# A change to a kernel

A Trainium2 kernel in Tile for eight cores. Each change is traced through the code before it is run; then its result is given, and at the end why.

## The reference

~~~python
import math
import jax, jax.numpy as jnp
from jax import lax
import numpy as np
D_MODEL = 2048
BATCH = 1
SEQ = 1024
DEPTH = 1
HEAD_DIM = 64
N_Q_HEADS = D_MODEL // 128
N_KV_HEADS = 4
Q_PER_KV = N_Q_HEADS // N_KV_HEADS
ATTN_W = N_Q_HEADS * HEAD_DIM
KV_W = N_KV_HEADS * HEAD_DIM
WINDOW = 128
BLOCK = 128
SSM_W = D_MODEL // 2
GROUP = 16
N_GROUPS = SSM_W // GROUP
STATE = 64
IN_SIZES = (ATTN_W, KV_W, KV_W, ATTN_W, SSM_W, SSM_W, D_MODEL, D_MODEL)
IN_W = sum(IN_SIZES)
NORM_EPS = 1e-6
kernel_name = "hybrid_swa_sink_s5_gated_merge"
def rms_norm(x, w):
    xf = x.astype(jnp.float32)
    y = xf * lax.rsqrt(jnp.mean(xf * xf, axis=-1, keepdims=True) + NORM_EPS)
    return (y * w.astype(jnp.float32)).astype(x.dtype)
def sliding_window_attention(q, k, v, sinks):
    b, l = q.shape[0], q.shape[1]
    nb = l // BLOCK
    qb = q.reshape(b, nb, BLOCK, N_KV_HEADS, Q_PER_KV, HEAD_DIM)
    kb = k.reshape(b, nb, BLOCK, N_KV_HEADS, HEAD_DIM)
    vb = v.reshape(b, nb, BLOCK, N_KV_HEADS, HEAD_DIM)
    k_prev = jnp.concatenate([jnp.zeros_like(kb[:, :1]), kb[:, :-1]], axis=1)
    v_prev = jnp.concatenate([jnp.zeros_like(vb[:, :1]), vb[:, :-1]], axis=1)
    kk = jnp.concatenate([k_prev, kb], axis=2)
    vv = jnp.concatenate([v_prev, vb], axis=2)
    scale = 1.0 / math.sqrt(HEAD_DIM)
    scores = jnp.einsum('bnqgrd,bnsgd->bngrqs', qb, kk).astype(jnp.float32) * scale
    q_loc = jnp.arange(BLOCK)[:, None] + BLOCK
    k_loc = jnp.arange(2 * BLOCK)[None, :]
    diff = q_loc - k_loc
    k_abs = (jnp.arange(nb)[:, None, None] - 1) * BLOCK + k_loc[None]
    valid = (diff >= 0)[None] & (diff < WINDOW)[None] & (k_abs >= 0)
    scores = jnp.where(valid[None, :, None, None], scores, -1e30)
    sink = jnp.broadcast_to(
        sinks.astype(jnp.float32).reshape(1, 1, N_KV_HEADS, Q_PER_KV, 1, 1),
        scores.shape[:-1] + (1,))
    probs = jax.nn.softmax(jnp.concatenate([scores, sink], axis=-1), axis=-1)[..., :-1]
    out = jnp.einsum('bngrqs,bnsgd->bnqgrd', probs.astype(v.dtype), vv)
    return out.reshape(b, l, ATTN_W)
def s5_ssm(u, A_re, A_im, log_dt, B_re, B_im, C_re, C_im, D_skip):
    dt = jnp.exp(log_dt)[:, None]
    mag = jnp.exp(dt * A_re)
    ab_re = mag * jnp.cos(dt * A_im)
    ab_im = mag * jnp.sin(dt * A_im)
    num_re = ab_re - 1.0
    num_im = ab_im
    den = A_re * A_re + A_im * A_im
    cf_re = (num_re * A_re + num_im * A_im) / den
    cf_im = (num_im * A_re - num_re * A_im) / den
    bu_re = jnp.einsum('blgh,gph->blgp', u, B_re)
    bu_im = jnp.einsum('blgh,gph->blgp', u, B_im)
    b_re = cf_re * bu_re - cf_im * bu_im
    b_im = cf_re * bu_im + cf_im * bu_re
    a_re = jnp.broadcast_to(ab_re, b_re.shape)
    a_im = jnp.broadcast_to(ab_im, b_im.shape)
    def combine(e1, e2):
        a1r, a1i, b1r, b1i = e1
        a2r, a2i, b2r, b2i = e2
        return (a2r * a1r - a2i * a1i,
                a2r * a1i + a2i * a1r,
                a2r * b1r - a2i * b1i + b2r,
                a2r * b1i + a2i * b1r + b2i)
    _, _, s_re, s_im = lax.associative_scan(combine, (a_re, a_im, b_re, b_im), axis=1)
    y = (jnp.einsum('blgp,ghp->blgh', s_re, C_re)
         - jnp.einsum('blgp,ghp->blgh', s_im, C_im)
         + D_skip * u)
    return y
def setup_float32(seed: int = 0) -> dict:
    key = jax.random.key(0)
    ks = jax.random.split(key, 20)
    f32 = jnp.float32
    n = jnp.arange(STATE, dtype=f32)
    x = jax.random.normal(ks[0], (BATCH, SEQ, D_MODEL), f32)
    norm_w = 1.0 + 0.02 * jax.random.normal(ks[1], (D_MODEL,), f32)
    w_in = jax.random.normal(ks[2], (D_MODEL, IN_W), f32) * D_MODEL ** -0.5
    q_norm_w = 1.0 + 0.02 * jax.random.normal(ks[3], (HEAD_DIM,), f32)
    k_norm_w = 1.0 + 0.02 * jax.random.normal(ks[4], (HEAD_DIM,), f32)
    sinks = jax.random.normal(ks[5], (N_Q_HEADS,), f32)
    w_attn_proj = jax.random.normal(ks[6], (ATTN_W, D_MODEL), f32) * ATTN_W ** -0.5
    A_re = -0.5 + 0.01 * jax.random.normal(ks[7], (N_GROUPS, STATE), f32)
    A_im = math.pi * n[None, :] + 0.01 * jax.random.normal(ks[8], (N_GROUPS, STATE), f32)
    log_dt = jax.random.uniform(ks[9], (N_GROUPS,), f32, math.log(1e-3), math.log(1e-1))
    b_scale = (2.0 * GROUP) ** -0.5
    B_re = jax.random.normal(ks[10], (N_GROUPS, STATE, GROUP), f32) * b_scale
    B_im = jax.random.normal(ks[11], (N_GROUPS, STATE, GROUP), f32) * b_scale
    c_scale = (2.0 * STATE) ** -0.5
    C_re = jax.random.normal(ks[12], (N_GROUPS, GROUP, STATE), f32) * c_scale
    C_im = jax.random.normal(ks[13], (N_GROUPS, GROUP, STATE), f32) * c_scale
    D_skip = jax.random.normal(ks[14], (N_GROUPS, GROUP), f32)
    w_glu = jax.random.normal(ks[15], (SSM_W, 2 * SSM_W), f32) * SSM_W ** -0.5
    b_glu = 0.01 * jax.random.normal(ks[16], (2 * SSM_W,), f32)
    w_ssm_proj = jax.random.normal(ks[17], (SSM_W, D_MODEL), f32) * SSM_W ** -0.5
    w_out = jax.random.normal(ks[18], (D_MODEL, D_MODEL), f32) * D_MODEL ** -0.5
    return {"x": x, "norm_w": norm_w, "w_in": w_in, "q_norm_w": q_norm_w,
            "k_norm_w": k_norm_w, "sinks": sinks, "w_attn_proj": w_attn_proj,
            "A_re": A_re, "A_im": A_im, "log_dt": log_dt, "B_re": B_re, "B_im": B_im,
            "C_re": C_re, "C_im": C_im, "D_skip": D_skip, "w_glu": w_glu,
            "b_glu": b_glu, "w_ssm_proj": w_ssm_proj, "w_out": w_out}
def reference_float32(x, norm_w, w_in, q_norm_w, k_norm_w, sinks, w_attn_proj, A_re, A_im,
              log_dt, B_re, B_im, C_re, C_im, D_skip, w_glu, b_glu, w_ssm_proj, w_out):
    b, l, _ = x.shape
    split_pts = list(np.cumsum(IN_SIZES)[:-1])
    f32 = jnp.float32
    for _layer in range(DEPTH):
        h = rms_norm(x, norm_w)
        proj = h @ w_in
        q, k, v, a_gate, u, z, g_a, g_s = jnp.split(proj, split_pts, axis=-1)
        q = rms_norm(q.reshape(b, l, N_Q_HEADS, HEAD_DIM), q_norm_w)
        k = rms_norm(k.reshape(b, l, N_KV_HEADS, HEAD_DIM), k_norm_w)
        v = v.reshape(b, l, N_KV_HEADS, HEAD_DIM)
        attn = sliding_window_attention(q, k, v, sinks)
        y_a = (attn * jax.nn.silu(a_gate)) @ w_attn_proj
        u_g = u.reshape(b, l, N_GROUPS, GROUP).astype(f32)
        y_ssm = s5_ssm(u_g, A_re.astype(f32), A_im.astype(f32), log_dt.astype(f32),
                       B_re.astype(f32), B_im.astype(f32), C_re.astype(f32),
                       C_im.astype(f32), D_skip.astype(f32))
        y_ssm = jax.nn.gelu(y_ssm.reshape(b, l, SSM_W)).astype(x.dtype)
        glu_a, glu_b = jnp.split(y_ssm @ w_glu + b_glu, 2, axis=-1)
        y_s = (glu_a * jax.nn.sigmoid(glu_b) * jax.nn.silu(z)) @ w_ssm_proj
        merged = jax.nn.sigmoid(g_a) * y_a + jax.nn.sigmoid(g_s) * y_s
        x = x + merged @ w_out
    return x
_drawn_inputs = setup_float32
def setup_float32(seed=0):
    import zlib
    import numpy as np
    out = dict(_drawn_inputs(seed))
    spreads = {}
    factors = {'norm_w': 8.0,
     'q_norm_w': 8.0,
     'k_norm_w': 8.0,
     'sinks': 120.986,
     'A_re': 64.0,
     'A_im': 64.0,
     'log_dt': 64.0,
     'B_re': 64.0,
     'B_im': 64.0,
     'C_re': 64.0,
     'C_im': 64.0,
     'b_glu': 56.206}
    for name, (base, spread) in spreads.items():
        noise = np.random.default_rng([zlib.crc32(name.encode()), seed]).standard_normal(out[name].shape)
        drawn = base * np.exp(spread * noise) if base else spread * noise
        out[name] = __import__('jax').numpy.asarray(drawn.astype(out[name].dtype))
    for name, factor in factors.items():
        out[name] = (out[name] * factor).astype(out[name].dtype)
    return out
def setup_inputs():
    return {k: jnp.asarray(v).astype(jnp.bfloat16) for k, v in setup_float32(0).items()}
def reference(**inputs):
    out = reference_float32(**{k: v.astype(jnp.float32) for k, v in inputs.items()})
    return jax.tree.map(lambda v: v.astype(jnp.bfloat16), out)
~~~

## The kernel

This version passes the check below. Parts that the changes do not touch are left out, as marked.

~~~python
import math
from concourse import mybir
import concourse.bass as bass
from concourse.replica_groups import PhysicalAddress, get_dma_mask_from_physical, logical_to_physical_core_id
BF = mybir.dt.bfloat16
F32 = mybir.dt.float32
AF = mybir.ActivationFunctionType
ALU = mybir.AluOpType
AX = mybir.AxisListType
MAGIC = 12582912.0
TURN = 6.283185
PIECES = [(0, 2), (2, 2), (4, 4), (8, 4), (12, 4)]
GROUPS = [list(range(8))]
SEGS = [(0, 256), (256, 256), (512, 200), (712, 184), (896, 128)]
def input_shard_spec():
    r = ("core_a", "core_b", "hbm")
    return {
        "x": (None, r, None),
        "A_re": (r, None), "A_im": (r, None), "log_dt": (r,),
        "B_re": (r, None, None), "B_im": (r, None, None),
        "C_re": (r, None, None), "C_im": (r, None, None),
        "D_skip": (r, None), "sinks": (r,),
        "w_attn_proj": (None, r), "w_ssm_proj": (None, r),
    }
def kernel(tc, ins, outs):
    nc = tc.nc
    V, A, G, T = nc.vector, nc.scalar, nc.gpsimd, nc.tensor
    out = outs[0].rearrange("o t d -> (o t) d")
    x = ins["x"].rearrange("o t d -> (o t) d")
    w_in = ins["w_in"].rearrange("(k p) n -> p k n", p=128)
    w_glu = ins["w_glu"].rearrange("(k p) n -> p k n", p=128)
    w_out = ins["w_out"].rearrange("(k p) n -> p k n", p=128)
    w_ap = ins["w_attn_proj"].rearrange("(k p) n -> p k n", p=128)
    w_sp = ins["w_ssm_proj"].rearrange("(k p) n -> p k n", p=128)
    def chip(arm):
        first = arm.logical - arm.logical % 8
        return arm.logical % 8, [logical_to_physical_core_id(first + r, arm.node_id_4, trn_type="TRN2") for r in range(8)]
    def engines(a, b):
        return bin(get_dma_mask_from_physical(a, b)).count("1")
    def after(dma, inst):
        tc.add_manual_dep(dma.ins, inst.ins.name, mybir.DependencyInfo(
            mybir.DependencyClass.Sync, mybir.DependencyReason.DATA), reason="load order")
    from contextlib import ExitStack
    with ExitStack() as st:
        st.enter_context(nc.allow_non_contiguous_dma(reason="small parameter loads"))
        st.enter_context(nc.allow_low_precision(reason="bf16 operands"))
        cst = st.enter_context(tc.sbuf_pool(name="cst", bufs=1))
# ... lines 48 to 50 left out
        def R(kb, shape, dt, name):
            return reg.tile(shape, dt, name=name, offset=int(kb * 1024))
        ps = st.enter_context(tc.psum_pool(name="ps", bufs=1))
        aux = ["aux0", "aux1", "aux2"]
        def bank(tag, shape=(128, 512), dt=F32):
            slot = tag
            if tag == "aux":
                slot = aux.pop(0)
                aux.append(slot)
            return ps.tile(list(shape), dt, name=tag, tag=slot, bufs={"mm": 2, "att": 3}.get(tag, 1))
        ET = mybir.EngineType
# ... lines 62 to 64 left out
        nw16 = cst.tile([16, 128], BF, name="nw16")
        for a, b in XP3:
            nc.sync.dma_start(out=xs[:, a:b], in_=x[:, a:b])
        nc.sync.dma_start(out=nw16[:], in_=ins["norm_w"].rearrange("(k p) -> k p", p=128))
        pid = nc.sync.partition_id()
        quad = pid // 2
        odd = pid % 2
        def load_w(name, off, kb, n=128):
            t = R(kb, [128, 16, n], BF, name)
            d = nc.sync.dma_start(out=t[:], in_=w_in[:, :, bass.ds(pid * n + off, n)])
            return t, d
        ldt = cst.tile([128, 8], BF, name="ldt")
        A.dma_start(out=ldt[:], in_=ins["log_dt"][:].unsqueeze(0).to_broadcast([128, 8]))
        pid_a = A.partition_id()
        wu = R(32, [128, 16, 128], BF, "wu")
        A.dma_start(out=wu[:, 0:12], in_=w_in[:, 0:12, bass.ds(pid_a * 128 + 2560, 128)])
        wqkv = R(36, [128, 16, 192], BF, "wqkv")
        nc.sync.dma_start(out=wqkv[:, 0:4, 0:128], in_=w_in[:, 0:4, bass.ds(pid * 128, 128)])
        cl = cst.tile([128, 2, 2, 64], BF, name="cl")
        for i, nm in enumerate(("C_re", "C_im")):
            nc.sync.dma_start(out=cl[:, i, 0], in_=ins[nm].rearrange("g h p -> (g h) p"))
        dsk8 = cst.tile([8, 16], BF, name="dsk8")
        nc.sync.dma_start(out=dsk8[:], in_=ins["D_skip"][:, :])
        bri = cst.tile([128, 2, 8, 16], BF, name="bri")
        nc.sync.dma_start(out=bri[64:128, 1], in_=ins["B_im"].rearrange("g p h -> p g h"))
        idf = cst.tile([128, 128], F32, name="idf")
        G.memset(idf[:], 1.0)
        G.affine_select(out=idf[:], in_=idf[:], pattern=[[-1, 128]], compare_op=ALU.is_equal, fill=0.0, base=0, channel_multiplier=1)
        a8 = cst.tile([8, 2, 64], BF, name="a8")
        G.dma_start(out=a8[:, 0], in_=ins["A_re"][:, :])
        G.dma_start(out=a8[:, 1], in_=ins["A_im"][:, :])
        idb = cst.tile([128, 128], BF, name="idb")
        hp = tc.manual_schedule(engines={ET.DVE, ET.PE, ET.Pool, ET.Activation})
        hp.__enter__()
        V.tensor_copy(idb[:], idf[:])
        def load_b(i, nm, hfs=(0, 1)):
            for hf in hfs:
                G.dma_start(out=bri[64 * hf:64 * hf + 64, i], in_=ins[nm].rearrange("g p h -> p g h"))
        mhalf = cst.tile([128, 8], F32, name="mhalf")
        V.memset(mhalf[:], -0.5)
        NT = 17
        ntab = cst.tile([128, NT], F32, name="ntab")
        G.iota(ntab[:, 0:9], pattern=[[1, 9]], base=0, channel_multiplier=0, allow_small_or_imprecise_dtypes=True)
        G.iota(ntab[:, 9:17], pattern=[[-1, 8]], base=7, channel_multiplier=0, allow_small_or_imprecise_dtypes=True)
        ctab = cst.tile([128, 128], F32, name="ctab")
        G.iota(ctab[:], pattern=[[1, 128]], base=0, channel_multiplier=0, allow_small_or_imprecise_dtypes=True)
        ph = cst.tile([128, 4], F32, name="ph")
        V.memset(ph[0:64, 0:1], 0.25)
        V.memset(ph[64:128, 0:1], 0.0)
        V.memset(ph[0:64, 1:2], 0.5)
        V.memset(ph[64:128, 1:2], 0.25)
        V.memset(ph[0:64, 2:3], 1.0)
        V.memset(ph[64:128, 2:3], -1.0)
        V.memset(ph[:, 3:4], 0.25 * TURN)
        ss = cst.tile([128, 4], F32, name="ss")
        rs = cst.tile([128, 1], F32, name="rs")
        dtb = cst.tile([128, 8], F32, name="dtb")
        r8 = cst.tile([8, 2, 2, 64], BF, name="r8")
        prm = cst.tile([128, 2, 8], F32, name="prm")
        ZT = cst.tile([128, 2, 8], F32, name="ZT")
        dg = cst.tile([128, 128], BF, name="dg")
        nwf = cst.tile([128, 16], F32, name="nwf")
        junk = R(88, [128, 2048], BF, "junk")
        hm = [R(160 + k0 / 4, [128, n, 128], BF, f"hm{k0}") for k0, n in PIECES]
        hT = [R(2 * k0, [128, 8, n, 128], BF, f"hT{k0}") for k0, n in PIECES]
        at = {k0 + i: (j, i) for j, (k0, n) in enumerate(PIECES) for i in range(n)}
        def H(k, r0, r1=None):
            j, i = at[k]
            return hT[j][:, r0, i] if r1 is None else hT[j][:, r0:r1, i]
        kT = R(124, [128, 8, 128], BF, "kT")
        vb = big.tile([128, 8, 64], BF, name="vb")
        xcm = tc.collective(replica_groups=GROUPS, shared_outs=[t[:] for t in hT] + [kT[:], vb[:]], sems=len(PIECES) + 2)
        xcc = xcm.__enter__()
        load_b(0, "B_re")
        load_b(1, "B_im", (0,))
        def square(e, i, a, b):
            if e is V:
                V.scalar_tensor_tensor(out=junk[:, a:b], in0=xs[:, a:b], scalar=1.0, in1=xs[:, a:b], op0=ALU.mult, op1=ALU.mult, accum_out=ss[:, i:i + 1])
            else:
                A.activation(out=junk[:, a:b], in_=xs[:, a:b], func=AF.Square, accum_out=ss[:, i:i + 1])
        square(V, 0, 0, 1024)
        square(A, 1, 1280, 1536)
        square(A, 2, 1536, 2048)
        V.scalar_tensor_tensor(out=ss[:, 0:1], in0=ss[:, 0:1], scalar=2048e-6, in1=ss[:, 1:2], op0=ALU.add, op1=ALU.add)
        square(V, 3, 1024, 1280)
        V.scalar_tensor_tensor(out=rs[:], in0=ss[:, 2:3], scalar=ss[:, 0:1], in1=ss[:, 3:4], op0=ALU.add, op1=ALU.add)
        G.tensor_tensor(out=rs[:], in0=rs[:], in1=mhalf[:, 0:1], op=ALU.pow)
        A.activation(out=dtb[:], in_=ldt[:], func=AF.Exp)
        V.tensor_copy(r8[:], a8[:].unsqueeze(2).to_broadcast([8, 2, 2, 64]))
        warm = bank("aux")
        for i in range(24):
            T.matmul(warm[:, 0:128], lhsT=idb[:], rhs=idb[:], start=True, stop=True)
        warm = bank("aux")
        for i in range(3):
            T.matmul(warm[:], lhsT=idb[:], rhs=xs[:, 0:512], start=True, stop=True)
        pp = bank("aux", [128, 2, 8], BF)
        for j in range(2):
            T.transpose(pp[:, j], r8[:, j].rearrange("p a d -> p (a d)"), idb[0:8, 0:8])
        pn = bank("aux", [128, 16], BF)
        T.transpose(pn[:], nw16[:], idb[0:16, 0:16])
        V.tensor_copy(prm[:], pp[:])
        V.tensor_scalar(dg[:], idf[:], rs[:, 0:1], math.sqrt(2048.0), ALU.mult, ALU.mult)
        V.tensor_tensor(out=ZT[:], in0=prm[:], in1=dtb[:].unsqueeze(1).to_broadcast([128, 2, 8]), op=ALU.mult)
        V.tensor_copy(nwf[:], pn[:])
        Z, TH = ZT[:, 0], ZT[:, 1]
        def frac(t, tmp):
            V.tensor_scalar(tmp, t, MAGIC, MAGIC, ALU.add, ALU.subtract)
            V.tensor_tensor(out=t, in0=t, in1=tmp, op=ALU.subtract)
        t88 = cst.tile([128, 8], F32, name="t88")
        thb = TH.unsqueeze(2).to_broadcast([128, 8, NT])
        ntb = ntab[:].unsqueeze(1).to_broadcast([128, 8, NT])
        NA = 16 * NT + 24
        ang = R(80, [128, NA], F32, "ang")
        angt = R(81.25, [128, NA], F32, "angt")
        sn = R(82.5, [128, NA], F32, "sn")
        nth = R(83.75, [128, 8, NT], F32, "nth")
        zn = R(84.5, [128, 8, NT], F32, "zn")
        tn = R(85.25, [128, 8, NT], F32, "tn")
        rc = R(86, [128, 8, NT], F32, "rc")
        mag = R(86.75, [128, 8, NT], F32, "mag")
        XYa = ang[:, 0:16 * NT].rearrange("p (x g n) -> p x g n", x=2, g=8)
        hp4 = []
        for j in range(4):
            p = bank(("att", "aux")[j % 2], [128, 4, 128])
            hp4.append(p)
            for i in range(4):
                k = 4 * j + i
                mx0 = T.matmul(p[:, i], lhsT=xs[:, 128 * k:128 * k + 128], rhs=dg[:], start=True, stop=True)
            if j == 2:
                V.tensor_scalar(TH, TH, 1.0 / (2 * math.pi), None, ALU.mult)
                frac(TH, t88[:])
                V.tensor_tensor(out=zn[:], in0=Z.unsqueeze(2).to_broadcast([128, 8, NT]), in1=ntb, op=ALU.mult)
                A.activation(out=tn[:], in_=zn[:], func=AF.Tanh, scale=0.5)
            for m, (k0, n) in enumerate(PIECES):
                if k0 // 4 != j:
                    continue
                if j % 2 == 0:
                    hm0 = V.tensor_tensor(out=hm[m][:], in0=p[:, k0 % 4:k0 % 4 + n], in1=nwf[:, k0:k0 + n].unsqueeze(2).to_broadcast([128, n, 128]), op=ALU.mult)
                else:
                    for i in range(n):
                        ev = A.activation(out=hm[m][:, i], in_=p[:, i], func=AF.Copy, scale=nwf[:, k0 + i:k0 + i + 1])
                        if j == 1 and i == 1:
                            after(nc.sync.dma_start(out=wqkv[:, 4:8, 0:128], in_=w_in[:, 4:8, bass.ds(pid * 128, 128)]), ev)
            if j == 1:
                after(nc.sync.dma_start(out=wu[:, 12:16], in_=w_in[:, 12:16, bass.ds(pid * 128 + 2560, 128)]), ev)
                after(nc.sync.dma_start(out=wqkv[:, 8:12, 0:128], in_=w_in[:, 8:12, bass.ds(pid * 128, 128)]), ev)
        dsin = cst.tile([128, 1], F32, name="dsin")
        A.activation(out=dsin[:], in_=ph[:, 1:2], func=AF.Sin)
        warm = bank("aux")
        for i in range(4):
            T.matmul(warm[:], lhsT=idb[:], rhs=xs[:, 0:512], start=True, stop=True)
        V.tensor_copy(cl[:, :, 1], cl[:, :, 0])
        d8 = cst.tile([8, 8, 16], BF, name="d8")
        V.tensor_copy(d8[:], dsk8[:].unsqueeze(1).to_broadcast([8, 8, 16]))
        V.tensor_tensor(out=nth[:], in0=thb, in1=ntb, op=ALU.mult)
        for i in range(2):
            V.tensor_scalar(XYa[:, i], nth[:], ph[:, i:i + 1], None, ALU.add)
        misc = ang[:, 16 * NT:].rearrange("p (a g) -> p a g", a=3)
        V.tensor_scalar(misc[:, 0], TH, 0.25, None, ALU.add)
        V.tensor_copy(misc[:, 1], TH)
        V.tensor_scalar(misc[:, 2], TH, 0.5, None, ALU.mult)
        frac(ang[:], angt[:])
        mask = cst.tile([128, 256], BF, name="mask")
        incs = []
        for j in range(len(PIECES)):
            incs.append(xcc.remote_dma_broadcast_einops(hT[j][:], hm[j][:], remote_sem=xcc.sems[j], repeat="R p k t -> S p R k t"))
        G.memset(mask[:], 0.0)
        G.affine_select(out=mask[:], in_=mask[:], pattern=[[-1, 256]], compare_op=ALU.is_ge, fill=-1e30, base=128, channel_multiplier=1)
        G.affine_select(out=mask[:], in_=mask[:], pattern=[[1, 256]], compare_op=ALU.is_gt, fill=-1e30, base=0, channel_multiplier=-1)
        V.tensor_scalar(rc[:], tn[:], -1.0, 1.0, ALU.mult, ALU.add)
        V.reciprocal(out=rc[:], in_=rc[:])
        psi = cst.tile([128, 8], F32, name="psi")
        V.tensor_scalar(psi[:], TH, 8.0, None, ALU.mult)
        frac(psi[:], t88[:])
        V.tensor_scalar(psi[:], psi[:], ph[:, 2:3], None, ALU.mult)
        V.scalar_tensor_tensor(out=mag[:], in0=tn[:], scalar=1.0, in1=rc[:], op0=ALU.add, op1=ALU.mult)
        xcc.wait_inc(xcc.sems[0], incs[0], acquire=[hT[0][:]])
        pu = [bank("mm") for _ in range(2)]
        def u_piece(k0, n):
            for hf in range(2):
                for k in range(k0, k0 + n):
                    m = T.matmul(pu[hf][:], lhsT=wu[:, k], rhs=H(k, 4 * hf, 4 * hf + 4), start=(k == 0), stop=(k == 15))
            return m
        gate = u_piece(*PIECES[0])
        pc = bank("aux", [128, 2, 128], BF)
        for i in range(2):
            T.transpose(pc[:, i], cl[:, i].rearrange("p a d -> p (a d)"), idb[:])
        pd = bank("aux", [128, 8], BF)
        T.transpose(pd[:], d8[:].rearrange("p t h -> p (t h)"), idb[0:8, 0:8])
        A.activation(out=sn[:], in_=ang[:], func=AF.Sin, scale=TURN)
        em1 = cst.tile([128, 8], F32, name="em1")
        V.scalar_tensor_tensor(out=em1[:], in0=tn[:, :, 1], scalar=2.0, in1=rc[:, :, 1], op0=ALU.mult, op1=ALU.mult)
        cri = R(94.25, [128, 2, 8, 16], F32, "cri")
        V.tensor_scalar(cri[:].rearrange("p i g h -> p (i g h)"), pc[:].rearrange("p i m -> p (i m)"), ph[:, 2:3], None, ALU.mult)
        dsk = cst.tile([128, 8], BF, name="dsk")
        V.tensor_copy(dsk[:], pd[:])
        sm = sn[:, 16 * NT:].rearrange("p (a g) -> p a g", a=3)
        XY = R(92, [128, 2, 8, NT], F32, "XY")
        V.tensor_tensor(out=XY[:], in0=sn[:, 0:16 * NT].rearrange("p (x g n) -> p x g n", x=2, g=8),
                        in1=mag[:].unsqueeze(1).to_broadcast([128, 2, 8, NT]), op=ALU.mult)
        nr = cst.tile([128, 2, 8], F32, name="nr")
        na = cst.tile([128, 2, 8], F32, name="na")
        den = cst.tile([128, 8], F32, name="den")
        cf = cst.tile([128, 2, 8], F32, name="cf")
        V.tensor_tensor(out=nr[:, 0], in0=em1[:], in1=sm[:, 0], op=ALU.mult)
        V.tensor_tensor(out=na[:, 0], in0=sm[:, 2], in1=sm[:, 2], op=ALU.mult)
        V.scalar_tensor_tensor(out=nr[:, 0], in0=na[:, 0], scalar=-2.0, in1=nr[:, 0], op0=ALU.mult, op1=ALU.add)
        V.tensor_tensor(out=nr[:, 1], in0=mag[:, :, 1], in1=sm[:, 1], op=ALU.mult)
        V.tensor_tensor(out=na[:], in0=prm[:], in1=prm[:], op=ALU.mult)
        V.tensor_tensor(out=den[:], in0=na[:, 0], in1=na[:, 1], op=ALU.add)
        V.reciprocal(out=den[:], in_=den[:])
        V.tensor_tensor(out=na[:], in0=nr[:], in1=prm[:], op=ALU.mult)
        V.tensor_tensor(out=cf[:, 0], in0=na[:, 0], in1=na[:, 1], op=ALU.add)
        V.tensor_tensor(out=na[:, 0], in0=nr[:, 1], in1=prm[:, 0], op=ALU.mult)
        V.tensor_tensor(out=na[:, 1], in0=nr[:, 0], in1=prm[:, 1], op=ALU.mult)
        V.tensor_tensor(out=cf[:, 1], in0=na[:, 0], in1=na[:, 1], op=ALU.subtract)
        V.tensor_tensor(out=cf[:], in0=cf[:], in1=den[:].unsqueeze(1).to_broadcast([128, 2, 8]), op=ALU.mult)
        cfb = cf[:].unsqueeze(3).to_broadcast([128, 2, 8, 8])
        XP = R(93.25, [128, 4, 8, 8], F32, "XP")
        Xd, Yd = XY[:, 0, :, 9:17], XY[:, 1, :, 9:17]
        V.tensor_tensor(out=XP[:, 0:2], in0=XY[:, :, :, 9:17], in1=cfb, op=ALU.mult)
        V.tensor_tensor(out=XP[:, 0], in0=XP[:, 0], in1=XP[:, 1], op=ALU.add)
        V.tensor_tensor(out=XP[:, 2], in0=Yd, in1=cf[:, 0].unsqueeze(2).to_broadcast([128, 8, 8]), op=ALU.mult)
        V.tensor_tensor(out=XP[:, 3], in0=Xd, in1=cf[:, 1].unsqueeze(2).to_broadcast([128, 8, 8]), op=ALU.mult)
        V.tensor_tensor(out=XP[:, 2], in0=XP[:, 2], in1=XP[:, 3], op=ALU.subtract)
        WT = R(164, [128, 8, 9, 16], BF, "WT")
# ... lines 291 to 295 left out
                            in1=bri[:, i].unsqueeze(2).to_broadcast([128, 8, 8, 16]), op=ALU.mult)
        V.tensor_tensor(out=WT[:, :, 0:8].rearrange("p g n h -> p g (n h)"), in0=wt2[:, 0], in1=wt2[:, 1], op=ALU.add)
        rot = R(128, [128, 2, 1024], F32, "rot")
        rtmp = R(136, [128, 1024], F32, "rtmp")
        for g in range(8):
            A.activation(out=rot[:, 1, 128 * g:128 * g + 128], in_=ctab[:], func=AF.Copy, scale=psi[:, g:g + 1])
        frac(rot[:, 1], rtmp[:])
        A.activation(out=rot[:, 0], in_=rot[:, 1], func=AF.Abs)
        A.activation(out=rot[:, 1], in_=rot[:, 1], func=AF.Sin, scale=TURN)
        A.activation(out=rot[:, 0], in_=rot[:, 0], func=AF.Sin, scale=-TURN, bias=ph[:, 3:4])
        swp = cst.tile([128, 128], BF, name="swp")
        V.tensor_copy(swp[:, 0:64], idb[:, 64:128])
        V.tensor_copy(swp[:, 64:128], idb[:, 0:64])
        V0 = R(155.5, [128, 8, 9, 16], BF, "V0")
        vt2 = R(144, [128, 2, 8, 144], F32, "vt2")
        def v0_part(i):
            if i < 2:
                G.tensor_tensor(out=vt2[:, i].rearrange("p g (n h) -> p g n h", h=16),
                                in0=XY[:, i, :, 0:9].unsqueeze(3).to_broadcast([128, 8, 9, 16]),
                                in1=cri[:, i].unsqueeze(2).to_broadcast([128, 8, 9, 16]), op=ALU.mult)
            else:
                G.tensor_tensor(out=V0[:].rearrange("p g n h -> p g (n h)"), in0=vt2[:, 0], in1=vt2[:, 1], op=ALU.add)
        for j in range(1, len(PIECES)):
            xcc.wait_inc(xcc.sems[j], incs[j], acquire=[hT[j][:]])
            if j < 4:
                v0_part(j - 1)
        hp.__exit__(None, None, None)
        pqs, hls = {}, {}
        for i in range(3):
            pqs[i] = bank("att", [128, 2, 192])
        pqs[3] = bank("aux", [128, 2, 192])
        held = aux.pop()
        def q_piece(k0, n, parts=(0, 1, 2, 3)):
            for i in parts:
                for b in range(2):
                    for k in range(k0, k0 + n):
                        T.matmul(pqs[i][:, b, 0:128], lhsT=H(k, 2 * i + b), rhs=wqkv[:, k, 0:128],
                                 start=(k == 0 and b == 0), stop=(k == 15 and b == 1))
        for j, (k0, n) in enumerate(PIECES):
            if j:
                u_piece(k0, n)
            if j < 4:
                q_piece(k0, n)
        after(nc.sync.dma_start(out=wqkv[:, 12:16, 0:128], in_=w_in[:, 12:16, bass.ds(pid * 128, 128)]), gate)
        after(nc.sync.dma_start(out=wqkv[:, :, 128:192], in_=w_in[:, :, bass.ds(quad * 64 + odd * 256 + 1024, 64)]), gate)
        kqw = cst.tile([128, 2, 64], BF, name="kqw")
        snk = cst.tile([128, 2], BF, name="snk")
        after(nc.sync.dma_start(out=kqw[:, 0], in_=ins["k_norm_w"][:].unsqueeze(0).to_broadcast([128, 64])), gate)
        after(nc.sync.dma_start(out=kqw[:, 1], in_=ins["q_norm_w"][:].unsqueeze(0).to_broadcast([128, 64])), gate)
        after(nc.sync.dma_start(out=snk[:], in_=ins["sinks"][:].unsqueeze(0).to_broadcast([128, 2])), gate)
        wa, d = load_w("wa", 1536, 48)
        after(d, gate)
        wz, d = load_w("wz", 3584, 44)
        after(d, gate)
        wg = R(68, [128, 8, 2, 128], BF, "wg")
        for i in range(2):
            d = nc.sync.dma_start(out=wg[:, :, i], in_=w_glu[:, :, bass.ds(pid * 128 + 1024 * i, 128)])
            after(d, gate)
        bglu = cst.tile([128, 2], BF, name="bglu")
        for i in range(2):
            nc.sync.dma_start(out=bglu[:, i:i + 1], in_=ins["b_glu"][:].unsqueeze(1)[bass.ds(pid * 128 + 1024 * i, 128), :])
        wga, d = load_w("wga", 4608, 52, 256)
        after(d, gate)
        wgs, d = load_w("wgs", 6656, 60, 256)
        after(d, gate)
        wap = R(72, [128, 8, 256], BF, "wap")
        after(nc.sync.dma_start(out=wap[:], in_=w_ap), gate)
        wsp = R(76, [128, 8, 256], BF, "wsp")
        after(nc.sync.dma_start(out=wsp[:], in_=w_sp), gate)
        kw = cst.tile([128, 64], F32, name="kw")
        snkf = cst.tile([128, 2], F32, name="snkf")
# ... lines 367 to 372 left out
        def kv_part(i):
            for b in range(2):
                for k in range(16):
                    m = T.matmul(pqs[i][:, b, 128:192], lhsT=H(k, 2 * i + b), rhs=wqkv[:, k, 128:192], start=(k == 0), stop=(k == 15))
            return m
        rqs = {}
        def norm_a(i):
            pq = pqs[i]
            q3 = pq[:].rearrange("p j (s d) -> p j s d", s=3)
            sq = R(96 + 1.5 * (i % 2), [128, 2, 3, 64], F32, f"sq{i}")
            A.activation(out=sq[:], in_=q3, func=AF.Square)
            rq = wk.tile([128, 2, 3], F32, name="rq", tag="rq", bufs=4)
            V.tensor_reduce(out=rq[:], in_=sq[:], axis=AX.X, op=ALU.add)
            V.tensor_scalar(rq[:], rq[:], 1.0 / 64, 1e-6, ALU.mult, ALU.add)
            G.tensor_tensor(out=rq[:].rearrange("p j s -> p (j s)"), in0=rq[:].rearrange("p j s -> p (j s)"), in1=mhalf[:, 0:6], op=ALU.pow)
            A.activation(out=vs[:, 2 * i:2 * i + 2], in_=pq[:, :, 128:192], func=AF.Copy)
            rqs[i] = rq
        def norm_b(i):
# ... lines 391 to 395 left out
            kh = ks[:, 2 * i:2 * i + 2]
            A.activation(out=kh[:, :, 0], in_=qn[:, :, 2], func=AF.Copy)
            V.tensor_tensor(out=kh[:, :, 1], in0=qn[:, :, 2], in1=kh[:, :, 0], op=ALU.subtract)
            hl = R(102 + 2 * (i % 2), [128, 2, 2, 2, 2, 64], BF, f"hl{i}")
            for e in range(2):
                qb = qn[:, :, e].unsqueeze(2).to_broadcast([128, 2, 2, 64])
                A.activation(out=hl[:, :, e, 0], in_=qb, func=AF.Copy)
                V.tensor_tensor(out=hl[:, :, e, 1], in0=qb, in1=hl[:, :, e, 0], op=ALU.subtract)
            hls[i] = hl
        def t_q(i):
            p = bank("att", [128, 2, 4, 128], BF)
            for j in range(2):
                for e in range(2):
                    for s in range(2):
                        T.transpose(p[:, j, 2 * e + s], hls[i][:, j, e, s].rearrange("p a d -> p (a d)"), idb[:])
            if i % 2 == 0:
                V.tensor_copy(qT[:, 2 * i:2 * i + 2], p[:])
            else:
                A.activation(out=qT[:, 2 * i:2 * i + 2], in_=p[:], func=AF.Copy)
        def swap_kv():
            p = bank("att", [128, 8, 128], BF)
            for b in range(8):
                T.transpose(p[:, b], ks[:, b].rearrange("p a d -> p (a d)"), idb[:])
            A.activation(out=kTs[:, 0:4], in_=p[:, 0:4], func=AF.Copy)
            V.tensor_copy(kTs[:, 4:8], p[:, 4:8])
            for arm in tc.SwitchCoreId([ET.Pool], n=256):
# ... lines 422 to 424 left out
                for p in (first, first + 1):
                    to = PhysicalAddress.from_phys(phys[p], node_id=arm.node_id_4)
                    xcc.remote_dma(dst[:], src[:], remote_sem=xcc.sems[len(PIECES) + sem], pid=to.pnc, routing_id=to.rid,
                                  dma_engine_mask=get_dma_mask_from_physical(phys[rank], phys[p]))
                for i, t in enumerate((kT, vb)):
                    xcc.wait_inc(xcc.sems[len(PIECES) + i], engines(phys[first + i], phys[rank]), acquire=[t[:]])
            xcm.__exit__(None, None, None)
        sa = big.tile([128, 1024], BF, name="sa")
        zs = big.tile([128, 1024], BF, name="zs")
        mg = {}
        def silu2(s, hf):
            def done(p):
                t = wk.tile([128, 512], BF, name="ta", tag="gt", bufs=4)
                A.activation(out=t[:], in_=p[:], func=AF.Tanh, scale=0.5)
                V.scalar_tensor_tensor(out=s[:, 512 * hf:512 * hf + 512], in0=t[:], scalar=1.0, in1=p[:], op0=ALU.add, op1=ALU.mult)
            return done
        def gate_of(hf, i, m, f):
            def done(p):
                g = R(36 + 4 * hf + 2 * i + m, [128, 512], BF, f"mg{hf}{i}{m}")
                A.activation(out=g[:], in_=p[:], func=AF.Tanh, scale=0.5)
                V.tensor_scalar(g[:], g[:], f, f, ALU.mult, ALU.add)
                mg[hf, i, m] = g
            return done
# ... lines 448 to 450 left out
        def filler():
            for w, c0, hf, done in units:
                p = bank("mm")
                for k in range(16):
                    T.matmul(p[:], lhsT=w[:, k, c0:c0 + 128], rhs=H(k, 4 * hf, 4 * hf + 4), start=(k == 0), stop=(k == 15))
                    if k == 15:
                        done(p)
                    yield
        fl = filler()
        done_f = [0]
        def F(n):
            done_f[0] += n
            for _ in range(n):
                next(fl)
        uT = R(160, [128, 1024], BF, "uT")
        ub = R(157.75, [128, 8, 8, 16], BF, "ub")
        U = R(175, [128, 8, 128], BF, "U")
        WS = R(168, [128, 8, 192], BF, "WS")
        def ssm_a0():
            V.tensor_copy(uT[:, 0:512], pu[0][:])
            V.tensor_copy(uT[:, 512:1024], pu[1][:])
        def ssm_ws():
            pw = bank("aux", [128, 8, 128], BF)
            for g in range(8):
                T.transpose(pw[:, g], WT[:, g, 0:8].rearrange("p n h -> p (n h)"), idb[:])
            A.activation(out=WS[:, :, 0:128], in_=pw[:], func=AF.Copy)
            V.tensor_copy(WS[:, :, 128:192], pw[:, :, 0:64])
        def ssm_a():
            ptc = bank("aux", [128, 8, 128], BF)
            uv = uT[:].rearrange("p (c t) -> p t c", t=8)
            for t in range(8):
                T.transpose(ptc[:, t], uv[:, t], idb[:])
            for i in range(2):
                src = ptc[:, 4 * i:4 * i + 4].rearrange("p t (g h) -> p t g h", g=8)
                dst = ub[:, :, 4 * i:4 * i + 4].rearrange("p g t h -> p t g h")
                if i == 0:
                    V.tensor_copy(dst, src)
                else:
                    A.activation(out=dst, in_=src, func=AF.Copy)
        def ssm_b():
            pt = bank("aux", [128, 8, 128], BF)
            for g in range(8):
                T.transpose(pt[:, g], ub[:, g].rearrange("p t h -> p (t h)"), idb[:])
            V.tensor_copy(U[:, 0:4], pt[:, 0:4])
            A.activation(out=U[:, 4:8], in_=pt[:, 4:8], func=AF.Copy)
        w1 = R(136, [128, 1024], F32, "w1")
        w2 = R(140, [128, 1024], F32, "w2")
# ... lines 498 to 504 left out
        TP = R(173, [128, 8, 128], BF, "TP")
        def ssm_c(g4):
            sl = slice(512 * g4, 512 * g4 + 512)
            for sw, (dst, tab) in enumerate(((w1, 0), (w2, 1))):
                p = bank("aux")
                for i in range(4):
                    g = 4 * g4 + i
                    T.matmul(p[:, 128 * i:128 * i + 128], lhsT=WS[:, g, 64 * sw:64 * sw + 128], rhs=U[:, g], start=True, stop=True)
                V.tensor_tensor(out=dst[:, sl], in0=p[:], in1=rot[:, tab, sl], op=ALU.mult)
        def ssm_cs(g4):
            sl = slice(512 * g4, 512 * g4 + 512)
            V.tensor_tensor(out=w1[:, sl], in0=w1[:, sl], in1=w2[:, sl], op=ALU.add)
            V.tensor_tensor_scan(rr[:, sl], m8[:].rearrange("p g c -> p (g c)")[:, sl], w1[:, sl], 0.0, ALU.mult, ALU.add)
            A.activation(out=rrb[:, sl], in_=rr[:, sl], func=AF.Copy)
        def ssm_d(g4):
            sl = slice(512 * g4, 512 * g4 + 512)
            gs4 = slice(4 * g4, 4 * g4 + 4)
            p = bank("aux")
            G.tensor_tensor(out=d1[:, sl], in0=rr[:, sl], in1=rot[:, 0, sl], op=ALU.mult)
            T.matmul(p[:], lhsT=swp[:], rhs=rrb[:, sl], start=True, stop=True)
            V.tensor_tensor(out=d2[:, sl], in0=p[:], in1=rot[:, 1, sl], op=ALU.mult)
            V.tensor_tensor(out=sp[:, gs4, 1:128], in0=d1[:].rearrange("p (g c) -> p g c", g=8)[:, gs4, 0:127],
                            in1=d2[:].rearrange("p (g c) -> p g c", g=8)[:, gs4, 0:127], op=ALU.subtract)
        def ssm_tp():
            for g4 in range(2):
                p = bank(("aux", "att")[g4], [128, 4, 128])
                T.matmul(p[:], lhsT=idb[:], rhs=DD[:, 4 * g4:4 * g4 + 4], start=True, stop=False)
                for m in range(4):
                    for i in range(4):
# ... lines 534 to 540 left out
                else:
                    A.activation(out=TP[:, 4:8], in_=p[:], func=AF.Copy)
        def ssm_e():
            for g4 in range(2):
                p = bank("aux", [128, 4, 8, 16])
                for i in range(4):
                    g = 4 * g4 + i
                    T.matmul(p[:, i].rearrange("p t h -> p (t h)"), lhsT=U[:, g], rhs=TP[:, g], start=True, stop=False)
                    T.matmul(p[:, i].rearrange("p t h -> p (t h)"), lhsT=sp[:, g], rhs=V0[:, g, 1:9].rearrange("p n h -> p (n h)"), start=False, stop=True)
                A.activation(out=yt[:, :, 4 * g4:4 * g4 + 4].rearrange("p t g h -> p g t h"), in_=p[:], func=AF.Gelu_apprx_tanh)
        def gather(dsts, srcs):
            with tc.collective(replica_groups=GROUPS, shared_outs=[t[:] for t in dsts], sems=len(dsts)) as cc:
                incs = [cc.remote_dma_broadcast_einops(d[:], s, remote_sem=cc.sems[i], repeat="R p f -> S p R f") for i, (d, s) in enumerate(zip(dsts, srcs))]
                for i, d in enumerate(dsts):
                    cc.wait_inc(cc.sems[i], incs[i], acquire=[d[:]])
        yG = [R(80 + 8 * h, [128, 8, 512], BF, f"yG{h}") for h in range(2)]
        def ssm_f():
            py = bank("aux", [128, 8, 128], BF)
            for t in range(8):
                T.transpose(py[:, t], yt[:, t].rearrange("p g h -> p (g h)"), idb[:])
            for hf in range(2):
                dst = ys[:, 512 * hf:512 * hf + 512].rearrange("p (c t) -> p t c", t=8)
                src = py[:, :, 64 * hf:64 * hf + 64]
                if hf == 0:
                    V.tensor_copy(dst, src)
                else:
                    A.activation(out=dst, in_=src, func=AF.Copy)
            gather(yG, [ys[:, 0:512], ys[:, 512:1024]])
        gated = big.tile([128, 1024], BF, name="gated")
        Ps, PTs = {}, {}
        wgates = []
        def scores(gr):
            pS = []
            mx = wk.tile([128, 2, 2], F32, name="mx", tag="mx")
            for j in range(2):
                b = 2 * gr + j
                s0 = 128 if b == 0 else 0
                p = bank("att", [128, 2, 256])
                for e in range(2):
                    for s in range(2):
# ... lines 581 to 588 left out
            nm = wk.tile([128, 2, 2], F32, name="nm", tag="nm")
            sb = snkf[:].unsqueeze(1).to_broadcast([128, 2, 2])
            V.tensor_tensor(out=nm[:], in0=mx[:], in1=sb, op=ALU.max)
            es = wk.tile([128, 2, 2], F32, name="es", tag="es")
            V.tensor_tensor(out=es[:], in0=sb, in1=nm[:], op=ALU.subtract)
            V.tensor_scalar(nm[:], nm[:], -1.0, None, ALU.mult)
            P = R(106 + 2 * (gr % 2), [128, 2, 2, 256], BF, f"P{gr}")
            dn = wk.tile([128, 2, 2], F32, name="dn", tag="dn")
            if gr == 0:
                V.memset(P[:, 0, :, 0:128], 0.0)
            for j in range(2):
                b = 2 * gr + j
                s0 = 128 if b == 0 else 0
                for e in range(2):
                    A.activation(out=P[:, j, e, s0:256], in_=pS[j][:, e, s0:256], func=AF.Exp, bias=nm[:, j, e:e + 1], accum_out=dn[:, j, e:e + 1])
            A.activation(out=es[:], in_=es[:], func=AF.Exp)
            V.tensor_tensor(out=dn[:], in0=dn[:], in1=es[:], op=ALU.add)
            V.reciprocal(out=dn[:], in_=dn[:])
            V.tensor_scalar(dn[:], dn[:], 0.5, None, ALU.mult)
            for j in range(2):
                for e in range(2):
                    V.tensor_scalar(P[:, j, e], P[:, j, e], dn[:, j, e:e + 1], None, ALU.mult)
            Ps[gr] = P
        def t_p(gr):
            for j in range(2):
                b = 2 * gr + j
                pT = bank("aux", [128, 2, 2, 128], BF)
                k0 = 1 if b == 0 else 0
                for e in range(2):
                    for kk in range(k0, 2):
                        T.transpose(pT[:, e, kk], Ps[gr][:, j, e, 128 * kk:128 * kk + 128], idb[:])
                PT = R(110 + j, [128, 2, 2, 128], BF, f"PT{b}")
                if j == 0:
                    A.activation(out=PT[:, :, k0:2], in_=pT[:, :, k0:2], func=AF.Copy)
                else:
                    V.tensor_copy(PT[:, :, k0:2], pT[:, :, k0:2])
                PTs[b] = PT
        def pv(gr):
            po = bank("aux", [128, 2, 128])
            for j in range(2):
                b = 2 * gr + j
                k0 = 1 if b == 0 else 0
                for e in range(2):
                    for kk in range(k0, 2):
                        T.matmul(po[64 * e:64 * e + 64, j], lhsT=vb[:, b - 1 + kk], rhs=PTs[b][:, e, kk], start=(kk == k0), stop=(kk == 1))
            V.tensor_tensor(out=gated[:, 256 * gr:256 * gr + 256], in0=po[:].rearrange("p a b -> p (a b)"), in1=sa[:, 256 * gr:256 * gr + 256], op=ALU.mult)
        aG = [R(96 + 8 * h, [128, 8, 512], BF, f"aG{h}") for h in range(2)]
        bgf = cst.tile([128, 2], F32, name="bgf")
        gl = big.tile([128, 1024], BF, name="gl")
        gG = [R(112 + 8 * h, [128, 8, 512], BF, f"gG{h}") for h in range(2)]
        g1 = [R(160 + 2 * h, [128, 512], F32, f"g1{h}") for h in range(2)]
        def glu(hf):
            sl = slice(512 * hf, 512 * hf + 512)
            pb, pa = bank("att"), bank("aux")
            for i, p in ((1, pb), (0, pa)):
                for k in range(8):
                    T.matmul(p[:], lhsT=wg[:, k, i], rhs=yG[hf][:, k], start=(k == 0), stop=(k == 7))
            t = wk.tile([128, 512], BF, name="tb", tag="gt", bufs=4)
            A.activation(out=t[:], in_=pb[:], func=AF.Tanh, scale=0.5, bias=bgf[:, 1:2])
            V.scalar_tensor_tensor(out=g1[hf][:], in0=pa[:], scalar=bgf[:, 0:1], in1=zs[:, sl], op0=ALU.add, op1=ALU.mult)
            V.scalar_tensor_tensor(out=gl[:, sl], in0=t[:], scalar=1.0, in1=g1[hf][:], op0=ALU.add, op1=ALU.mult)
        mE = {h: [R(168 + 4 * h + 2 * m, [128, 8, 128], BF, f"me{h}{m}") for m in range(2)] for h in range(2)}
        def branch_a(hf):
            pas = [bank("att") for m in range(2)]
            for m in range(2):
                for k in range(8):
                    T.matmul(pas[m][:], lhsT=wap[:, k, 128 * m:128 * m + 128], rhs=aG[hf][:, k], start=(k == 0), stop=(k == 7))
            return pas
        def branch_s(hf, m, pas, cc, sem):
            mt = R(160 + 4 * hf + 2 * m, [128, 4, 2, 128], BF, f"mt{hf}{m}")
            pb = bank("aux")
            for k in range(8):
                T.matmul(pb[:], lhsT=wsp[:, k, 128 * m:128 * m + 128], rhs=gG[hf][:, k], start=(k == 0), stop=(k == 7))
            t1 = wk.tile([128, 512], BF, name="t1", tag="gt", bufs=4)
            t2 = wk.tile([128, 512], BF, name="t2", tag="gt", bufs=4)
            V.tensor_tensor(out=t1[:], in0=pas[m][:], in1=mg[hf, 0, m][:], op=ALU.mult)
            V.tensor_tensor(out=t2[:], in0=pb[:], in1=mg[hf, 1, m][:], op=ALU.mult)
            b4 = lambda t: t[:].rearrange("p (b f) -> p b f", b=4).unsqueeze(2).to_broadcast([128, 4, 2, 128])
            V.tensor_tensor(out=mt[:], in0=b4(t1), in1=b4(t2), op=ALU.add)
            return cc.remote_dma_broadcast_einops(mE[hf][m][:], mt[:].rearrange("p b w f -> p (b w) f"), remote_sem=sem, rearrange="R p S f -> S p R f")
        def output(hf, c0, n):
            p = bank("aux")
            for m in range(2):
                for r in range(8):
                    T.matmul(p[:, 0:n], lhsT=mE[hf][m][:, r], rhs=wo[:, 2 * r + m, c0:c0 + n], start=(m == 0 and r == 0), stop=(m == 1 and r == 7))
            ot = oGs[chunks.index((hf, c0, n))][:, 0]
            V.tensor_tensor(out=ot, in0=p[:, 0:n], in1=xo[:, hf, c0:c0 + n], op=ALU.add)
            return ot
        def store(hf, c0, n, oG):
            nc.sync.dma_start(out=out[512 * hf:512 * hf + 512, 2 * c0:2 * c0 + 2 * n].rearrange("(b p) c -> p b c", p=128),
                              in_=oG[:].rearrange("p (b w) c -> p b (w c)", w=2))
# ... lines 680 to 683 left out
        DD = R(171, [128, 8, 128], BF, "DD")
# ... lines 685 to 690 left out
        after(V.tensor_tensor(out=kw[:], in0=kqw[:, 0], in1=kqw[:, 1], op=ALU.mult), kv0)
# ... lines 692 to 781 left out
        NC = len(chunks)
# ... lines 783 to 785 left out
            def to_rank0(idx):
                for arm in tc.SwitchCoreId([ET.Pool, ET.SP], n=256):
                    rank, phys = chip(arm)
                    to = PhysicalAddress.from_phys(phys[0], node_id=arm.node_id_4)
                    inc = sum(engines(p, phys[0]) for p in phys[1:])
                    for i in idx:
                        if rank:
                            cc.remote_dma(oGs[i][:, rank], ots[i], remote_sem=cc.sems[2 + i], pid=to.pnc, routing_id=to.rid,
                                          dma_engine_mask=get_dma_mask_from_physical(phys[rank], phys[0]))
                        else:
                            cc.wait_inc(cc.sems[2 + i], inc, acquire=[oGs[i][:]])
                            store(*chunks[i], oGs[i])
# ... lines 798 to 808 left out
~~~

## The check

Each version is built for the chip and then run in the instruction-level simulator with its race detector on. The run must end, and the outputs must be finite and agree with the reference within bounds. A version can fail by a data race, a semaphore race, a deadlock, NaN or inf, wrong values, a read of memory that it has not written, or a refusal by the build. The simulator fills memory that was never written with NaN and refuses most reads of bytes that still belong to an earlier tile. Tile gives a tile its slot at its first write; tiles of one tag take their slots in the order in which the code first writes them, while other ready work may be reordered; a deadlock over slots is found when the kernel is built. The race detector takes semaphore waits and drains, with what follows from them, as order. Queue order serves between TensorE's matmuls and transposes, except in the row-tile case below; on another engine it does not order a compute instruction's write after an earlier compute instruction's read, whatever the distance. It also counts as data races, when nothing orders them, two engines on one PSUM bank and 32-partition quadrant, reads included; two matmuls from different row tiles of one tiling mode into one bank and quadrant; and two Pool instructions in which different Q7 cores both read or both write the same 16 partitions, the cores being counted from each operand's start partition. A wait on an engine's compute instruction covers its earlier compute instructions. Most reads of SBUF or PSUM bytes last written under another tensor's name are refused, padding included.

## Change 1, to the kernel above

~~~diff
--- before.py
+++ after.py
@@ -9,7 +9,7 @@
 AX = mybir.AxisListType
 MAGIC = 12582912.0
 TURN = 6.283185
-PIECES = [(0, 2), (2, 2), (4, 4), (8, 4), (12, 4)]
+PIECES = [(0, 1), (1, 1), (2, 2), (4, 2), (6, 2), (8, 4), (12, 4)]
 GROUPS = [list(range(8))]
 SEGS = [(0, 256), (256, 256), (512, 200), (712, 184), (896, 128)]
 def input_shard_spec():
@@ -183,6 +183,7 @@
         rc = R(86, [128, 8, NT], F32, "rc")
         mag = R(86.75, [128, 8, NT], F32, "mag")
         XYa = ang[:, 0:16 * NT].rearrange("p (x g n) -> p x g n", x=2, g=8)
+        dsin = cst.tile([128, 1], F32, name="dsin")
         hp4 = []
         for j in range(4):
             p = bank(("att", "aux")[j % 2], [128, 4, 128])
@@ -195,6 +196,8 @@
                 frac(TH, t88[:])
                 V.tensor_tensor(out=zn[:], in0=Z.unsqueeze(2).to_broadcast([128, 8, NT]), in1=ntb, op=ALU.mult)
                 A.activation(out=tn[:], in_=zn[:], func=AF.Tanh, scale=0.5)
+            if j == 3:
+                A.activation(out=dsin[:], in_=ph[:, 1:2], func=AF.Sin)
             for m, (k0, n) in enumerate(PIECES):
                 if k0 // 4 != j:
                     continue
@@ -203,13 +206,11 @@
                 else:
                     for i in range(n):
                         ev = A.activation(out=hm[m][:, i], in_=p[:, i], func=AF.Copy, scale=nwf[:, k0 + i:k0 + i + 1])
-                        if j == 1 and i == 1:
+                        if k0 == 4 and i == 1:
                             after(nc.sync.dma_start(out=wqkv[:, 4:8, 0:128], in_=w_in[:, 4:8, bass.ds(pid * 128, 128)]), ev)
-            if j == 1:
-                after(nc.sync.dma_start(out=wu[:, 12:16], in_=w_in[:, 12:16, bass.ds(pid * 128 + 2560, 128)]), ev)
-                after(nc.sync.dma_start(out=wqkv[:, 8:12, 0:128], in_=w_in[:, 8:12, bass.ds(pid * 128, 128)]), ev)
-        dsin = cst.tile([128, 1], F32, name="dsin")
-        A.activation(out=dsin[:], in_=ph[:, 1:2], func=AF.Sin)
+            if j == 2:
+                after(nc.sync.dma_start(out=wu[:, 12:16], in_=w_in[:, 12:16, bass.ds(pid * 128 + 2560, 128)]), hm0)
+                after(nc.sync.dma_start(out=wqkv[:, 8:12, 0:128], in_=w_in[:, 8:12, bass.ds(pid * 128, 128)]), hm0)
         warm = bank("aux")
         for i in range(4):
             T.matmul(warm[:], lhsT=idb[:], rhs=xs[:, 0:512], start=True, stop=True)
@@ -245,7 +246,7 @@
                 for k in range(k0, k0 + n):
                     m = T.matmul(pu[hf][:], lhsT=wu[:, k], rhs=H(k, 4 * hf, 4 * hf + 4), start=(k == 0), stop=(k == 15))
             return m
-        gate = u_piece(*PIECES[0])
+        u_piece(*PIECES[0])
         pc = bank("aux", [128, 2, 128], BF)
         for i in range(2):
             T.transpose(pc[:, i], cl[:, i].rearrange("p a d -> p (a d)"), idb[:])
@@ -317,8 +318,8 @@
                 G.tensor_tensor(out=V0[:].rearrange("p g n h -> p g (n h)"), in0=vt2[:, 0], in1=vt2[:, 1], op=ALU.add)
         for j in range(1, len(PIECES)):
             xcc.wait_inc(xcc.sems[j], incs[j], acquire=[hT[j][:]])
-            if j < 4:
-                v0_part(j - 1)
+            if 2 <= j < 5:
+                v0_part(j - 2)
         hp.__exit__(None, None, None)
         pqs, hls = {}, {}
         for i in range(3):
@@ -333,9 +334,13 @@
                                  start=(k == 0 and b == 0), stop=(k == 15 and b == 1))
         for j, (k0, n) in enumerate(PIECES):
             if j:
-                u_piece(k0, n)
-            if j < 4:
+                mu = u_piece(k0, n)
+            if j == 2:
+                gate = mu
+            if j < 3 or j == 5:
                 q_piece(k0, n)
+            elif j == 4:
+                q_piece(4, 4)
         after(nc.sync.dma_start(out=wqkv[:, 12:16, 0:128], in_=w_in[:, 12:16, bass.ds(pid * 128, 128)]), gate)
         after(nc.sync.dma_start(out=wqkv[:, :, 128:192], in_=w_in[:, :, bass.ds(quad * 64 + odd * 256 + 1024, 64)]), gate)
         kqw = cst.tile([128, 2, 64], BF, name="kqw")
~~~

### Trace

1. The hunks, in order.
 - `PIECES` goes from five entries to seven. It drives `hm`, `hT`, `at`/`H`, `sems=len(PIECES) + 2`, the broadcasts, the waits and the piece loops.
 - The `dsin` tile is created before the `for j in range(4)` loop.
 - The Sin ACTIVATE into `dsin` moves to `j == 3`, ahead of that trip's copies.
 - The `wqkv[:, 4:8]` load is conditioned on `k0 == 4 and i == 1`. The loads of `wu[:, 12:16]` and `wqkv[:, 8:12]` move to `j == 2` behind `hm0`, and the old `dsin` lines go.
 - The first `u_piece` no longer sets `gate`.
 - `v0_part(j - 2)` runs for `2 <= j < 5`.
 - `gate` becomes the last matmul of the piece at `j == 2`, and `q_piece` is called for j = 0, 1, 2, 5, plus `q_piece(4, 4)` at j = 4.

2. Buffers from `PIECES`. Each `hm` sits at `160 + k0 / 4` KiB and takes n·256 bytes.
 - The seven start at 160, 160.25, 160.5, 161, 161.5, 162 and 163 KiB and end at 164 KiB, without overlap.
 - Each `hT` sits at `2 * k0` KiB and takes 8·n·256 bytes, so 2n KiB. The starts are 0, 2, 4, 8, 12, 16, 24 and the end is 32 KiB, where `wu` begins.
 - `at` maps all of k = 0..15 once: k = 6 gives (4, 0), k = 7 gives (4, 1), k = 15 gives (6, 3). Layout is sound.

3. Semaphores. `sems=len(PIECES) + 2` is now 9.
 - Broadcast j uses `xcc.sems[j]` for j = 0..6, and `swap_kv` uses `xcc.sems[len(PIECES) + sem]`, so 7 and 8 if `sem` is 0 or 1, matching its waits with `i` in 0, 1. Part of `swap_kv` is left out.
 - `wait_inc` for j = 0 stands before the first `u_piece`, and the loop `range(1, len(PIECES))` waits for 1..6. Each semaphore has one broadcast and one wait with its own `incs[j]`. No count is shared.

4. The normalised copies, run by hand. The PSUM tile `p` is `[128, 4, 128]`, and `T.matmul(p[:, i], lhsT=xs[:, 128 * k:128 * k + 128], ...)` with k = 4j + i puts chunk 4j + i in slot i.
 - j = 0 (Vector branch): `in0=p[:, k0 % 4:k0 % 4 + n]` reads slot 0 for (0,1), slot 1 for (1,1), slots 2..3 for (2,2). The weights are `nwf[:, k0:k0 + n]`. Correct.
 - j = 2 (Vector): (8,4) reads slots 0..3. Correct.
 - j = 3 (Scalar branch): (12,4) reads `p[:, i]` for i = 0..3, which are chunks 12..15. Correct.
 - j = 1 (Scalar): does (6,2) get chunks 6 and 7? The line is `ev = A.activation(out=hm[m][:, i], in_=p[:, i], func=AF.Copy, scale=nwf[:, k0 + i:k0 + i + 1])`. For (4,2), i = 0, 1 reads slots 0, 1, chunks 4 and 5: right. For (6,2), i = 0, 1 again reads slots 0 and 1, chunks 4 and 5, scaled by `nwf` columns 6 and 7. Slots 2 and 3, which hold chunks 6 and 7, are never read.
 Before the change the odd trips had only pieces (4,4) and (12,4), with `k0 % 4 == 0`, so slot i and chunk k0 + i coincided. The split breaks that.

5. Does anything repair or mask that? `hm[4]` is what broadcast 4 sends into `hT[4]`, and `H(6, ...)` and `H(7, ...)` read `hT[4]`.
 - The contractions over k in `u_piece`, `q_piece(4, 4)`, `kv_part` and `filler` therefore multiply weight rows 768..1023 by normalised features 512..767 instead. The addresses are written and in bounds, so nothing is refused; the numbers are finite.
 - The size: two of sixteen chunks of h are replaced by independent data on every core. The error energy of a projection is about 2·2/16 of its own, a relative error near 0.5 in q, k, v, gates, u and z.
 - The spread of `norm_w` is scaled by 8, so h and the projections are of order 8, and the merged branch is not negligible beside `x`. Rounding tolerance cannot hold this.

6. The moved Sin. `dsin` reads `ph[:, 1:2]`, written by the two memsets into column 1 long before. Nothing printed reads `dsin`. On Scalar it follows the Tanh into `tn` at j = 2 and precedes the Copy activations of j = 3. The Trainium skill's activation page says cheap functions such as copy are in every table set, so the copies stay valid after the switch. Legal and harmless.

7. The moved loads. `ev` at `k0 == 4, i == 1` exists when the `wqkv[:, 4:8]` DMA is issued; `hm0` is set at j = 0 and again at j = 2, so the new `after` calls have a producer.
 - `wu[:, 12:16]` is first read by `u_piece(12, 4)`, the last piece; `wqkv[:, 8:12]` by `q_piece(8, 4)` at j = 5.
 - Both DMAs precede those reads in program order and hang on a Vector multiply that depends on neither. No cycle forms.

8. The new `gate`. At j = 2, `mu` is the last matmul of `u_piece(2, 2)`, which needs chunks 2, 3 and `wu[:, 0:12]`, loaded on the Activation queue at the start.
 - The gated loads include `wqkv[:, 12:16]`, and the q pieces in this loop touch chunks 0..11 only: (0,1), (1,1), (2,2), (4,4), (8,4).
 - Tensor work up to the gate needs no gated load, so there is no circular wait. `gate` is bound before its first use after the loop.

9. Accumulation flags. `start=(k == 0 and b == 0)` fires in the first q piece only, and k = 0 still comes first. At j = 4 `q_piece(4, 4)` follows waits 3 and 4. In `u_piece`, `start=(k == 0)` and `stop=(k == 15)` fall in pieces 0 and 6. The call for chunks 12..15 of q is in lines left out; whether it indexes `PIECES` by number cannot be seen and carries no weight here.

10. `v0_part`. j = 2, 3, 4 gives 0, 1, 2: both products into `vt2`, then the sum into `V0`. `XY` and `cri` are written on Vector earlier. Same three calls as before, one wait later.

11. Weighing. Semaphores, space, slots and the moved loads close by the lines quoted. The fault of step 4 is certain on every schedule: piece (6,2) copies slots 0 and 1 instead of 2 and 3. No race, hang or unwritten read is met before it in the printed code, so the run should end with finite outputs far from the reference. The forecast is wrong values.

Verdict before the run: it gives wrong values (chance of passing: 3 in 100).

### Result

The version gave wrong values.

~~~text
AssertionError: relative error 1.190606e+00 > 2e-2
assert 1.1906064152316063 < 0.02
~~~

## Trying a fix

Step 4 found it: piece (6, 2) copies slots 0 and 1 of `p`, chunks 4 and 5, under the weights of chunks 6 and 7. The message's relative error 1.190606 against 2e-2 is likely that. The Scalar copy needs the slot offset `k0 % 4` that the Vector branch has.

~~~diff
--- before.py
+++ after.py
@@ -206,5 +206,5 @@
                 else:
                     for i in range(n):
-                        ev = A.activation(out=hm[m][:, i], in_=p[:, i], func=AF.Copy, scale=nwf[:, k0 + i:k0 + i + 1])
+                        ev = A.activation(out=hm[m][:, i], in_=p[:, k0 % 4 + i], func=AF.Copy, scale=nwf[:, k0 + i:k0 + i + 1])
                         if k0 == 4 and i == 1:
                             after(nc.sync.dma_start(out=wqkv[:, 4:8, 0:128], in_=w_in[:, 4:8, bass.ds(pid * 128, 128)]), ev)
~~~

With `k0 % 4 + i`, piece (6, 2) reads slots 2 and 3, and (4, 2) and (12, 4) keep theirs, so every chunk meets its own weight. No tile, count or order changes. The remaining risk is a second fault hidden by the first: the last q piece is called in lines left out, and a fixed index into `PIECES` there would now name another piece. That risk is modest. Chance of passing: 84 in 100.

The patched version passed the check.

The run confirms the slot offset as the cure: the one-line patch passes the check with all seven pieces kept. It was not run on a chip. It cures the fault, adds no order and gives up no part of the change. No printed line needs the same mend. The doubt about a fixed index into `PIECES` was a guess at left-out lines, and the run bore out no such fault.

## Why change 1 failed

The rule comes from the code: a slot of `p` is counted from the start of its trip of four chunks, while `i` counts from the start of the piece. The two agree only where `k0 % 4` is 0. The passing kernel was protected because its odd trips held only (4, 4) and (12, 4). A chip would read the same wrong slots, since the addresses are fixed in the program.

The trace in hindsight. Step 4 decided it, by running piece (6, 2) by hand, and step 5 showed that nothing downstream repairs it; both hold. The numbers recount: offsets 160 to 164 KiB for `hm`, 0 to 32 KiB for `hT`, nine semaphores. Step 5 is loose where it says that the spread of `norm_w` is scaled by 8: `factors` multiplies the whole vector by 8, and that is what makes h of order 8. Its energy ratio is an estimate for the projections, which the result does not measure. Steps 3 and 9 touched left-out lines (`sem` in `swap_kv`, the last q piece) and marked them so. The patched version passed with the moved loads, the moved Sin, the new `gate` and the new `v0_part` trips in place, which agrees with steps 6 to 10, though no run tested one of those hunks alone.

To carry over. When a list of pieces is split more finely, check every index that is relative to the piece against the buffer it reads: a piece that no longer begins at its bank's first slot needs its offset added in each engine's branch.
